# A change to a kernel

A Trainium2 kernel in Tile for eight cores. Each change is traced through the code before it is run; then its result is given, and at the end why.

## The inputs

From the reference program:

~~~python
D_MODEL = 1024
BATCH = 1
SEQ = 1024
DEPTH = 1
HEAD_DIM = 64
GRID_W = 64
NA_HEADS = 8
NA_KH_MAX = 8
NA_KW = 16
NA_QCB = NA_KW
NA_SPAN = 2 * NA_KW
SW_HEADS = 8
SW_KV_HEADS = 2
SW_WINDOW = 128
SW_BLOCK = 128
T5_BUCKETS = 32
T5_MAX_DIST = 128
FFN_HIDDEN = -(-8 * D_MODEL // (3 * 256)) * 256
A_W = NA_HEADS * HEAD_DIM
B_QW = SW_HEADS * HEAD_DIM
B_KVW = SW_KV_HEADS * HEAD_DIM
IN_WIDTHS = [A_W, A_W, A_W, B_QW, B_KVW, B_KVW, D_MODEL, D_MODEL]
IN_WIDTH = sum(IN_WIDTHS)
IN_SPLITS = list(np.cumsum(IN_WIDTHS)[:-1])
RMS_EPS = 1e-6
NEG_INF = -1e30
kernel_name = "hybrid_natten_swa_gated_encoder_block"
_drawn_inputs = setup_float32
def setup_float32(seed: int = 0) -> dict:
    key = jax.random.key(0)
    ks = jax.random.split(key, 18)
    f32 = jnp.float32
    def w(k, shape, fan_in):
        return jax.random.normal(k, shape, f32) * fan_in ** -0.5
    def gain(k, shape):
        return 1.0 + 0.05 * jax.random.normal(k, shape, f32)
    return {
        "x": jax.random.normal(ks[0], (BATCH, SEQ, D_MODEL), f32),
        "norm_mix": gain(ks[1], (DEPTH, D_MODEL)),
        "w_in": w(ks[2], (DEPTH, D_MODEL, IN_WIDTH), D_MODEL),
        "q_norm_a": gain(ks[3], (DEPTH, HEAD_DIM)),
        "k_norm_a": gain(ks[4], (DEPTH, HEAD_DIM)),
        "rpb_a": 0.1 * jax.random.normal(ks[5], (DEPTH, 2 * NA_KH_MAX - 1, 2 * NA_KW - 1, NA_HEADS), f32),
        "q_norm_b": gain(ks[6], (DEPTH, HEAD_DIM)),
        "k_norm_b": gain(ks[7], (DEPTH, HEAD_DIM)),
        "sink_b": 1.0 + 0.5 * jax.random.normal(ks[8], (DEPTH, SW_HEADS), f32),
        "t5_table": 0.1 * jax.random.normal(ks[9], (T5_BUCKETS, SW_HEADS), f32),
        "w_branch_a": w(ks[10], (DEPTH, A_W, D_MODEL), A_W),
        "w_branch_b": w(ks[11], (DEPTH, B_QW, D_MODEL), B_QW),
        "w_out": w(ks[12], (DEPTH, D_MODEL, D_MODEL), D_MODEL),
        "norm_ffn": gain(ks[13], (DEPTH, D_MODEL)),
        "w_gate": w(ks[14], (DEPTH, D_MODEL, FFN_HIDDEN), D_MODEL),
        "w_up": w(ks[15], (DEPTH, D_MODEL, FFN_HIDDEN), D_MODEL),
        "w_down": w(ks[16], (DEPTH, FFN_HIDDEN, D_MODEL), FFN_HIDDEN),
    }
def setup_float32(seed=0):
    import zlib
    import numpy as np
    out = dict(_drawn_inputs(seed))
    spreads = {}
    factors = {'norm_mix': 5.489,
     'q_norm_a': 8.0,
     'k_norm_a': 8.0,
     'rpb_a': 6.878,
     'q_norm_b': 8.0,
     'k_norm_b': 8.0,
     'sink_b': 8.0,
     't5_table': 8.0,
     'norm_ffn': 6.508}
    for name, (base, spread) in spreads.items():
        noise = np.random.default_rng([zlib.crc32(name.encode()), seed]).standard_normal(out[name].shape)
        drawn = base * np.exp(spread * noise) if base else spread * noise
        out[name] = __import__('jax').numpy.asarray(drawn.astype(out[name].dtype))
    for name, factor in factors.items():
        out[name] = (out[name] * factor).astype(out[name].dtype)
    return out
def setup_inputs():
    return {k: jnp.asarray(v).astype(jnp.bfloat16) for k, v in setup_float32(0).items()}
~~~

## The kernel

This version passes the check below.

~~~python
import numpy as np
import ml_dtypes
import concourse.bass as bass
from concourse import mybir
BF = mybir.dt.bfloat16
F16 = mybir.dt.float16
F32 = mybir.dt.float32
AF = mybir.ActivationFunctionType
ALU = mybir.AluOpType
AX = mybir.AxisListType
ALL = ("core_a", "core_b", "hbm")
GROUPS = [list(range(8))]
NEG = -1e30
EPS = 1e-6
SPAN = [0, 8, 24, 32]
TYPE = [0, 1, 1, 2]
NRING = 24
def input_shard_spec():
    return {
        "x": (None, ALL, None),
        "rpb_a": (None, None, None, ALL),
        "sink_b": (None, ALL),
        "t5_table": (None, ALL),
    }
def _t5_onehot():
    rel = np.arange(-128, 129)
    half, max_exact = 16, 8
    ret = (rel > 0).astype(np.int32) * half
    n = np.abs(rel)
    large = max_exact + (np.log(np.maximum(n, 1) / max_exact) / np.log(128 / max_exact) * (half - max_exact)).astype(np.int32)
    large = np.minimum(large, half - 1)
    bucket = ret + np.where(n < max_exact, n, large)
    oh = np.zeros((33, 512), np.float32)
    oh[32] = NEG
    for i, b in enumerate(bucket):
        oh[b, 127 + i] = 1.0
        oh[32, 127 + i] = 0.0
    return oh.astype(ml_dtypes.bfloat16)
def kernel(tc, ins, outs):
    nc = tc.nc
    ET = mybir.EngineType
    pid = nc.partition_id()
    out = outs[0][0]
    x = ins["x"][0]
    w_in = ins["w_in"][0]
    c_onehot = nc.inline_tensor(_t5_onehot(), name="c_onehot")
    c_neg = nc.inline_tensor(np.full((16, 3 * 15 * 32), NEG, np.float32).astype(ml_dtypes.bfloat16), name="c_neg")
    c_ident = nc.inline_tensor(np.eye(128, dtype=np.float16), name="c_ident")
    sel_np = np.zeros((2, 64, 4, 2, 32), np.float32)
    for j in range(4):
        for r in range(2):
            for c in range(32):
                sel_np[r, SPAN[j] + c, j, r, c] = 1.0
    cb_np = np.concatenate([np.eye(128), np.eye(128)[::-1], sel_np.reshape(128, 256)], axis=1)
    c_b = nc.inline_tensor(cb_np.astype(ml_dtypes.bfloat16), name="c_b")
    rskew = nc.dram_tensor("rskew", [3, 16, 15, 32], BF)
    tbrow = nc.dram_tensor("tbrow", [1, 512], BF)
    with tc.sbuf_pool(name="const", bufs=1) as cp, \
         tc.sbuf_pool(name="work", bufs=2) as wp, \
         tc.sbuf_pool(name="ring", bufs=1) as rp, \
         tc.psum_pool(name="ps", bufs=1) as pp, \
         tc.manual_schedule(engines={ET.PE, ET.Activation, ET.DVE, ET.Pool, ET.SP}):
        def ps(tag, shape=(128, 512), dt=F32):
            return pp.tile(list(shape), dt, tag=tag, bufs=2, name="ps_" + tag)
        def f32t():
            return wp.tile([128, 512], F32, tag="f4", bufs=4, name="f4")
        nc.scalar.preload_act_table_set("natural_log_exp_and_others")
        x_own = cp.tile([128, 1024], BF, name="x_own")
        nc.sync.dma_start(out=x_own[:], in_=x)
        wv = w_in.rearrange("(k p) c -> p k c", p=128)
        kv = pid // 4
        wq = [cp.tile([128, 8, 128], BF, name=f"wq{i}") for i in range(3)]
        for i, offs in enumerate(((pid * 64, pid * 64 + 1536), (pid * 64 + 512, kv * 64 + 2048), (kv * 64 + 2176, pid * 64 + 1024))):
            for h, off in enumerate(offs):
                nc.sync.dma_start(out=wq[i][:, :, h * 64:(h + 1) * 64], in_=wv[:, :, bass.ds(off, 64)])
        ident = cp.tile([128, 128], F16, name="ident")
        nc.scalar.dma_start(out=ident[:], in_=c_ident[:, :])
        g_rows = cp.tile([16, 128], BF, name="g_rows")
        nc.scalar.dma_start(out=g_rows[0:8], in_=ins["norm_mix"][0].rearrange("(k p) -> k p", p=128))
        nc.scalar.dma_start(out=g_rows[8:16], in_=ins["norm_ffn"][0].rearrange("(k p) -> k p", p=128))
        cb = cp.tile([128, 512], BF, name="cb")
        identb, flip, sel = cb[:, 0:128], cb[:, 128:256], cb[:, 256:512].rearrange("p (j c) -> p j c", j=4)
        onehot = cp.tile([33, 512], BF, name="onehot")
        t5 = cp.tile([33, 1], BF, name="t5")
        nc.scalar.dma_start(out=onehot[:], in_=c_onehot[:, :])
        gains = cp.tile([128, 2], BF, name="gains")
        sink = cp.tile([128, 1], BF, name="sink")
        hTo = [cp.tile([128, 2, 128], F16, name=f"hTo{h}") for h in range(4)]
        hT = [cp.tile([128, 8, 2, 128], F16, tag=f"big{h}", name=f"hT{h}") for h in range(4)]
        wgi = rp.tile([128, 8, 256], BF, tag="ring", bufs=NRING, name="wgi")
        with tc.collective(replica_groups=GROUPS, shared_outs=[h[:] for h in hT], sems=4) as cc:
            rt = ins["rpb_a"][0, 0:1, 0:1, 0:1]
            nc.gpsimd.dma_start(out=rskew.ap().rearrange("a b c d -> (a b c d)").rearrange("(p f) -> p f", p=16), in_=c_neg[:, :])
            nc.gpsimd.dma_start(out=t5[0:32], in_=ins["t5_table"][:, :])
            def src(off, ap):
                return bass.AP(tensor=rt.tensor, offset=rt.offset + off, ap=ap)
            def dst(off, ap):
                return bass.AP(tensor=rskew.ap().tensor, offset=off, ap=ap)
            TS = 16 * 480
            nc.gpsimd.dma_start(out=dst(TS, [[481, 16], [32, 15], [1, 16]]), in_=src(7, [[0, 16], [31, 15], [1, 16]]))
            nc.gpsimd.dma_start(out=dst(8 * 480, [[481, 8], [32, 15], [1, 16]]), in_=src(7, [[0, 8], [31, 15], [1, 16]]))
            nc.gpsimd.dma_start(out=dst(2 * TS + 8, [[481, 9], [32, 15], [1, 16]]), in_=src(7, [[0, 9], [31, 15], [1, 16]]))
            nc.gpsimd.dma_start(out=dst(0, [[32, 15], [480, 8], [1, 16]]), in_=src(15, [[31, 15], [-1, 8], [1, 16]]))
            nc.gpsimd.dma_start(out=dst(2 * TS + 9 * 480 + 16, [[32, 15], [480, 7], [1, 16]]), in_=src(6, [[31, 15], [-1, 7], [1, 16]]))
            warm = cp.tile([128, 512], BF, name="warm")
            nc.vector.memset(warm[:], 0.0)
            eps1 = cp.tile([128, 1], F32, name="eps1")
            nc.vector.memset(eps1[:], EPS)
            nc.vector.memset(t5[32:33], 1.0)
            blk64 = cp.tile([128, 128], BF, name="blk64")
            nc.vector.memset(blk64[:], 0.0)
            for h in range(2):
                nc.vector.memset(blk64[h * 64:(h + 1) * 64, h * 64:(h + 1) * 64], 1.0 / 64)
            ones = cp.tile([128, 128], BF, name="ones")
            nc.vector.memset(ones[:], 1.0 / 1024)
            bias_r = cp.tile([128, 2, 3, 384], BF, tag="br", name="bias_r")
            nc.vector.memset(bias_r[:], NEG)
            def warm_up(n):
                for _ in range(n):
                    w_ps = ps("s")
                    nc.tensor.matmul(w_ps[:], lhsT=warm[:, 0:128], rhs=warm[:], start=True, stop=True)
            ss = cp.tile([128, 2], F32, name="ss")
            junk = wp.tile([128, 1024], BF, tag="junk", bufs=1, name="junk")
            nc.scalar.activation(junk[:, 0:512], x_own[:, 0:512], AF.Square, accum_out=ss[:, 0:1])
            nc.vector.tensor_tensor_reduce(out=junk[:, 512:1024], in0=x_own[:, 512:1024], in1=x_own[:, 512:1024], scale=1.0, scalar=0.0,
                                           op0=ALU.mult, op1=ALU.add, accum_out=ss[:, 1:2])
            ssb = cp.tile([128, 1], F32, name="ssb")
            nc.vector.tensor_scalar(out=ssb[:], in0=ss[:, 1:2], scalar1=1.0 / 1024, scalar2=EPS, op0=ALU.mult, op1=ALU.add)
            rx = cp.tile([128, 1], F32, name="rx")
            nc.scalar.activation(rx[:], ss[:, 0:1], AF.Ln, bias=ssb[:], scale=1.0 / 1024)
            nc.scalar.activation(rx[:], rx[:], AF.Exp, scale=-0.5)
            ho = wp.tile([128, 1024], F16, tag="x", bufs=5, name="ho")
            warm_up(8)
            gt_ps = ps("tp", (128, 16), F16)
            g16 = cp.tile([16, 128], F16, name="g16")
            nc.vector.tensor_copy(g16[:], g_rows[:])
            nc.tensor.transpose(gt_ps[:], g16[:], ident[0:16, 0:16])
            gT = cp.tile([128, 16], F16, name="gT")
            nc.vector.tensor_copy(gT[:], gt_ps[:])
            g_mix, g_ffn = gT[:, 0:8], gT[:, 8:16]
            nc.vector.tensor_scalar(out=ho[:, 0:512], in0=x_own[:, 0:512], scalar1=rx[:], scalar2=None, op0=ALU.mult)
            nc.scalar.activation(ho[:, 512:1024], x_own[:, 512:1024], AF.Copy, scale=rx[:])
            sent = []
            for h in range(4):
                if h % 2 == 0:
                    tp = ps("tp", (128, 4, 128), F16)
                    for k in range(4):
                        nc.tensor.transpose(tp[:, k], ho[:, (2 * h + k) * 128:(2 * h + k + 1) * 128], ident[:])
                nc.vector.tensor_tensor(out=hTo[h][:], in0=tp[:, 2 * (h % 2):2 * (h % 2) + 2], in1=g_mix[:, 2 * h:2 * h + 2].unsqueeze(2).to_broadcast([128, 2, 128]), op=ALU.mult)
                d = hT[h][:].rearrange("p r k t -> p r (k t)")
                inc = cc.remote_dma_broadcast_einops(d, hTo[h][:].rearrange("p k t -> p (k t)"), remote_sem=cc.sems[h], repeat="R p f -> S p R f")
                sent.append((d, inc))
            tb_ps = ps("o")
            nc.tensor.matmul(tb_ps[0:1, :], lhsT=t5[:], rhs=onehot[:], start=True, stop=True)
            tb_sb = cp.tile([1, 512], BF, name="tb_sb")
            nc.scalar.copy(tb_sb[:], tb_ps[0:1, :])
            warm_up(5)
            for h, (d, inc) in enumerate(sent):
                cc.wait_inc(cc.sems[h], inc, acquire=[d])
        nc.gpsimd.dma_start(out=tbrow[:, :], in_=tb_sb[:])
        for i, (n, p0) in enumerate((("q_norm_a", 0), ("k_norm_a", 0), ("q_norm_b", 64), ("k_norm_b", 64))):
            nc.gpsimd.dma_start(out=gains[p0:p0 + 64, i % 2:i % 2 + 1], in_=ins[n][0].rearrange("(p o) -> p o", o=1))
        nc.gpsimd.dma_start(out=sink[:], in_=ins["sink_b"][0:1, 0:1].to_broadcast([128, 1]))
        nc.gpsimd.dma_start(out=cb[:], in_=c_b[:, :])
        for r in range(16):
            g, rs = r // 8, min(max(r - 4, 0), 8)
            c0 = (rs - 4 * g) * 32
            p0 = (r - 8 * g) * 16
            nc.sync.dma_start(out=bias_r[p0:p0 + 16, g, :, c0:c0 + 256],
                              in_=dst((rs - r + 7) * 32, [[480, 16], [TS, 3], [1, 256]]))
        bias_f = cp.tile([128, 384], BF, name="bias_f")
        nc.sync.dma_start(out=bias_f[:], in_=bass.AP(tensor=tbrow.ap().tensor, offset=0, ap=[[1, 128], [1, 384]]))
        bias_b = cp.tile([128, 384], BF, name="bias_b")
        gain = cp.tile([128, 1], F32, name="gain")
        nc.vector.scalar_tensor_tensor(out=gain[:], in0=gains[:, 0:1], scalar=-0.125, in1=gains[:, 1:2], op0=ALU.mult, op1=ALU.mult)
        nsink = cp.tile([128, 1], F32, name="nsink")
        nc.vector.tensor_scalar(out=nsink[:], in0=sink[:], scalar1=-1.0, scalar2=None, op0=ALU.mult)
        sb_mid = [cp.tile([128, 385], F32, name=f"sb_mid{i}") for i in range(3)]
        sb_end = [cp.tile([128, 257], F32, name=f"sb_end{i}") for i in range(2)]
        for s in sb_mid:
            nc.vector.tensor_copy(s[:, 384:385], nsink[:])
        for s in sb_end:
            nc.vector.tensor_copy(s[:, 256:257], nsink[:])
        def ring(shape, src_ap, name):
            t_ = rp.tile(shape, BF, tag="ring", bufs=NRING, name=name)
            nc.sync.dma_start(out=t_[:], in_=src_ap)
            return t_
        nc.sync.dma_start(out=wgi[:], in_=wv[:, :, bass.ds(pid * 256 + 2304, 256)])
        wab = []
        wba_v = ins["w_branch_a"][0].rearrange("(h d) n -> d h n", d=64)
        wbb_v = ins["w_branch_b"][0].rearrange("(h d) n -> d h n", d=64)
        for i in range(4):
            t_ = rp.tile([128, 2, 1024], BF, tag="ring", bufs=NRING, name="wab")
            nc.sync.dma_start(out=t_[0:64], in_=wba_v[:, 2 * i:2 * i + 2])
            nc.sync.dma_start(out=t_[64:128], in_=wbb_v[:, 2 * i:2 * i + 2])
            wab.append(t_)
        wo_v = ins["w_out"][0].rearrange("(k p) n -> p k n", p=128)
        wo = [ring([128, 2, 1024], wo_v[:, 2 * i:2 * i + 2], "wo") for i in range(4)]
        wg_v = ins["w_gate"][0].rearrange("(k p) n -> p k n", p=128)
        wu_v = ins["w_up"][0].rearrange("(k p) n -> p k n", p=128)
        wd_v = ins["w_down"][0].rearrange("(k p) n -> p k n", p=128)
        ffn_w = []
        for j in range(11):
            gt = ring([128, 8, 256], wg_v[:, :, j * 256:(j + 1) * 256], "gt")
            ut = ring([128, 8, 256], wu_v[:, :, j * 256:(j + 1) * 256], "ut")
            ffn_w.append((gt, ut))
        dn_w = []
        for hf in range(2):
            for i in range(0, 22, 4):
                n = min(4, 22 - i)
                dn_w.append(ring([128, n, 512], wd_v[:, i:i + n, hf * 512:(hf + 1) * 512], "dn"))
        qT = cp.tile([128, 1024], F16, name="qT")
        kT = cp.tile([128, 1024], F16, name="kT")
        qv = qT[0:64].rearrange("p (g j r c) -> p g j r c", g=2, j=4, r=8)
        kvw = kT[0:64].rearrange("p (r c) -> p r c", c=64)
        v_a = cp.tile([128, 4, 4, 64], BF, name="v_a")
        v_t = cp.tile([128, 8, 128], BF, name="v_t")
        pjs, rss, sqs = {}, {}, {}
        def mm_qk(h, i, ks=range(8)):
            if (h, i) not in pjs:
                pjs[h, i] = ps("o" if (h, i) == (1, 0) else "pj")
            for k in ks:
                nc.tensor.matmul(pjs[h, i][:], lhsT=wq[i][:, k], rhs=hT[k // 2][:, 4 * h:4 * h + 4, k % 2], start=(k == 0), stop=(k == 7))
        def sq_qk(h, i):
            sq = wp.tile([128, 512], BF, tag="sq", bufs=2, name="sq")
            nc.scalar.activation(sq[:], pjs[h, i][:], AF.Square)
            sqs[h, i] = sq
        def ms_qk(h, i):
            ms = ps("s")
            nc.tensor.matmul(ms[:], lhsT=blk64, rhs=sqs[h, i][:], start=True, stop=True)
            ln = f32t()
            nc.scalar.activation(ln[:], ms[:], AF.Ln, bias=eps1[:])
            rs = f32t()
            nc.scalar.activation(rs[:], ln[:], AF.Exp, scale=-0.5)
            rss[h, i] = rs
        def nm_qk(h, i):
            pj, rs = pjs[h, i], rss[h, i]
            if i:
                nc.vector.scalar_tensor_tensor(out=kT[:, h * 512:(h + 1) * 512], in0=pj[:], scalar=gain[:], in1=rs[:], op0=ALU.mult, op1=ALU.mult)
            else:
                nc.vector.tensor_tensor(out=qT[64:128, h * 512:(h + 1) * 512], in0=pj[64:128], in1=rs[64:128], op=ALU.mult)
        def nm_qa(h):
            pj, rs = pjs[h, 0], rss[h, 0]
            nc.vector.tensor_tensor(out=qv[:, h], in0=pj[0:64].rearrange("p (r j c) -> p j r c", r=8, j=4),
                                    in1=rs[0:64].rearrange("p (r j c) -> p j r c", r=8, j=4), op=ALU.mult)
        pvs = {}
        def mm_v(t):
            if t % 4 == 0:
                pvs[0] = ps("o", (128, 4, 128))
            for k in range(8):
                nc.tensor.matmul(pvs[0][:, t % 4], lhsT=hT[k // 2][:, t, k % 2], rhs=wq[2][:, k], start=(k == 0), stop=(k == 7))
            if t % 2:
                nc.scalar.copy(v_t[:, t - 1:t + 1], pvs[0][:, t % 4 - 1:t % 4 + 1])
        def mm_sel(G):
            pv = ps("tp")
            for j in range(4):
                for r2 in range(2):
                    nc.tensor.matmul(pv[r2 * 64:(r2 + 1) * 64, j * 64:(j + 1) * 64], lhsT=sel[:, j], rhs=v_t[:, 2 * G + r2, 64:128],
                                     start=True, stop=True)
            nc.scalar.copy(v_a[:, G], pv[:, 0:256].rearrange("p (j d) -> p j d", d=64))
        OT = cp.tile([128, 8, 128], BF, name="OT")
        OTf = OT[:].rearrange("p s t -> p (s t)")
        blk = {}
        def st_score(kind, n):
            s_ps = ps("s")
            if kind == "a":
                g, j = n // 4, n % 4
                nk = ne = 384
                nc.tensor.matmul(s_ps[:, 0:nk], lhsT=qT[0:64, n * 128:(n + 1) * 128],
                                 rhs=kvw[:, 4 * g:4 * g + nk // 32, SPAN[j]:SPAN[j] + 32], start=True, stop=True)
                s = wp.tile([128, 384], F32, tag="s", bufs=2, name="s")
                bias, init = bias_r[:, g, TYPE[j], 0:nk], 1e30
                vs = [v_a[:, g + c, j] for c in range(3)]
            else:
                lo, hi = max(0, n - 1), min(8, n + 2)
                nk = (hi - lo) * 128
                ne = nk + 1
                b0 = (lo - n + 1) * 128
                nc.tensor.matmul(s_ps[:, 0:nk], lhsT=qT[64:128, n * 128:(n + 1) * 128], rhs=kT[64:128, lo * 128:hi * 128], start=True, stop=True)
                s = sb_end[n // 7] if n in (0, 7) else sb_mid[n % 3]
                bias, init = bias_b[:, b0:b0 + nk], nsink[:]
                vs = [v_t[:, lo + c, 0:64] for c in range(hi - lo)]
            blk[kind, n] = (s_ps, s, bias, init, nk, ne, vs)
        def st_exp(kind, n):
            s_ps, s, bias, init, nk, ne, vs = blk[kind, n]
            m = wp.tile([128, 1], F32, tag="m", bufs=4, name="m")
            nc.vector.tensor_tensor_reduce(out=s[:, 0:nk], in0=s_ps[:, 0:nk], in1=bias, scale=1.0, scalar=init,
                                           op0=ALU.add, op1=ALU.min, accum_out=m[:])
            p = wp.tile([128, 385], F16, tag="p", bufs=2, name="p")
            sm = wp.tile([128, 1], F32, tag="sm", bufs=4, name="sm")
            nc.scalar.activation(p[:, 0:ne], s[:, 0:ne], AF.Exp, bias=m[:], scale=-1.0, accum_out=sm[:])
            blk[kind, n] = [p, nk, vs, sm]
        def st_rec(kind, n):
            sm = blk[kind, n][3]
            rs = wp.tile([128, 1], F32, tag="rs", bufs=4, name="rs")
            nc.vector.reciprocal(rs[:], sm[:])
            blk[kind, n][3] = rs
        def st_norm(kind, n):
            p, nk, vs, rs = blk[kind, n]
            pn = wp.tile([128, 384], F16, tag="pn", bufs=2, name="pn")
            nc.vector.tensor_scalar(out=pn[:, 0:nk], in0=p[:, 0:nk], scalar1=rs[:], scalar2=None, op0=ALU.mult)
            blk[kind, n] = [pn, nk, vs]
        def st_pt(kind, n):
            pn, nk, vs = blk[kind, n]
            tp = ps("tp", (128, 3, 128), F16)
            pT = wp.tile([128, 3, 128], F16, tag="pT", bufs=3, name="pT")
            w = nk // 128
            for c in range(w):
                nc.tensor.transpose(tp[:, c], pn[:, c * 128:(c + 1) * 128], ident[:])
            blk[kind, n] += [pT, tp]
        def st_ev(kind, n):
            pn, nk, vs, pT, tp = blk[kind, n]
            w = nk // 128
            if n % 2:
                nc.scalar.copy(pT[:, 0:w], tp[:, 0:w])
            else:
                nc.vector.tensor_copy(pT[:, 0:w], tp[:, 0:w])
        o_of = {}
        def st_o(kind, n):
            pn, nk, vs, pT, tp = blk[kind, n]
            h = n // 4
            if n % 4 == 0:
                o_of[kind] = ps("o")
            o = o_of[kind][0:64] if kind == "a" else o_of[kind][64:128]
            for c, v in enumerate(vs):
                nc.tensor.matmul(o[:, (n % 4) * 128:(n % 4 + 1) * 128], lhsT=v, rhs=pT[:, c], start=(c == 0), stop=(c == len(vs) - 1))
        def st_ot(kind, n):
            h = n // 4
            o = o_of[kind][0:64] if kind == "a" else o_of[kind][64:128]
            if n % 2:
                n0 = n % 4 - 1
                if kind == "a":
                    nc.vector.tensor_copy(OTf[0:64, h * 512:(h + 1) * 512].rearrange("p (r j c) -> p j r c", r=8, j=4)[:, n0:n0 + 2],
                                          o.rearrange("p (j r c) -> p j r c", j=4, r=8)[:, n0:n0 + 2])
                else:
                    nc.scalar.copy(OTf[64:128, (n - 1) * 128:(n + 1) * 128], o[:, n0 * 128:(n0 + 2) * 128])
        egs = [cp.tile([128, 8, 128], F16, name=f"egs{i}") for i in range(2)]
        eg = cp.tile([128, 2, 8, 128], F16, name="eg")
        gp_of = {}
        def st_gate(q):
            u, k = q // 8, q % 8
            i, h = u // 2, u % 2
            if k == 0:
                gp_of[0] = ps("pj")
            nc.tensor.matmul(gp_of[0][:], lhsT=wgi[:, k, i * 128:(i + 1) * 128], rhs=hT[k // 2][:, 4 * h:4 * h + 4, k % 2], start=(k == 0), stop=(k == 7))
            if k == 7:
                nc.scalar.activation(egs[i][:, 4 * h:4 * h + 4], gp_of[0][:].rearrange("p (s t) -> p s t", s=4), AF.Tanh, scale=0.5)
        def send_gate(i):
            d = eg[:, i]
            with tc.collective(replica_groups=GROUPS, shared_outs=[d], sems=1) as cc:
                inc = cc.remote_dma_broadcast_einops(d, egs[i][:], remote_sem=cc.sems[0], rearrange="R p S t -> S p R t")
                cc.wait_inc(cc.sems[0], inc, acquire=[d])
        for p in range(4):
            for h, i in ((0, 0), (0, 1), (1, 0)):
                mm_qk(h, i, (2 * p, 2 * p + 1))
        sq_qk(0, 0)
        sq_qk(0, 1)
        sq_qk(1, 0)
        mm_v(0)
        mm_v(1)
        ms_qk(0, 0)
        ms_qk(0, 1)
        nm_qk(0, 0)
        nm_qa(0)
        nm_qk(0, 1)
        mm_v(2)
        mm_v(3)
        bb_ps = ps("tp")
        nc.tensor.matmul(bb_ps[:, 0:384], lhsT=flip, rhs=bias_f[:], start=True, stop=True)
        nc.vector.tensor_scalar(out=bias_b[:], in0=bb_ps[:, 0:384], scalar1=-1.0, scalar2=None, op0=ALU.mult)
        ms_qk(1, 0)
        nm_qk(1, 0)
        nm_qa(1)
        mm_qk(1, 1)
        sq_qk(1, 1)
        order = [("b", i) for i in range(4)] + [("a", i) for i in range(4)] + [("b", i) for i in range(4, 8)] + [("a", i) for i in range(4, 8)]
        gq = [0]
        def fill(n):
            if n == 0:
                mm_v(4)
                ms_qk(1, 1)
                mm_v(5)
            elif n == 1:
                nm_qk(1, 1)
                for g in range(2):
                    nc.vector.tensor_scalar(out=bias_r[:, g], in0=bias_r[:, g], scalar1=-1.0, scalar2=None, op0=ALU.mult)
                mm_v(6)
            elif n == 2:
                mm_v(7)
                mm_sel(0)
            elif n == 3:
                for G in range(1, 4):
                    mm_sel(G)
            else:
                for _ in range(3):
                    if gq[0] < 32:
                        st_gate(gq[0])
                        gq[0] += 1
        st_score(*order[0])
        for n in range(18):
            if n < 16:
                st_exp(*order[n])
            if 0 <= n - 1 < 16:
                st_rec(*order[n - 1])
            if 0 <= n - 2 < 16:
                st_ev(*order[n - 2])
            if 0 <= n - 1 < 16:
                st_norm(*order[n - 1])
                st_pt(*order[n - 1])
            if n < 15:
                st_score(*order[n + 1])
            if 0 <= n - 3 < 16:
                st_ot(*order[n - 3])
            if 0 <= n - 2 < 16:
                st_o(*order[n - 2])
            fill(n)
            if n == 11:
                send_gate(0)
            if n == 15:
                send_gate(1)
        st_ot(*order[15])
        orecv = wp.tile([128, 8, 128], BF, tag="x", bufs=5, name="orecv")
        with tc.collective(replica_groups=GROUPS, shared_outs=[orecv[:]], sems=1) as cc:
            (recv,) = cc.sems
            inc = cc.remote_dma_broadcast_einops(orecv[:], OT[:], remote_sem=recv, rearrange="R p S t -> S p R t")
            cc.wait_inc(recv, inc, acquire=[orecv[:]])
        warm_up(5)
        nc.scalar.preload_act_table_set("natural_log_exp_and_others")
        yT = wp.tile([128, 8, 128], BF, tag="x", bufs=5, name="yT")
        f = lambda a: a.rearrange("p i t -> p (i t)")
        for hf in range(2):
            pa_ = ps("pj", (128, 4, 128))
            pb_ = ps("s", (128, 4, 128))
            for i in range(4):
                c = hf * 4 + (0, 2, 1, 3)[i]
                for r in range(8):
                    nc.tensor.matmul(pa_[:, i], lhsT=wab[r // 2][0:64, r % 2, c * 128:(c + 1) * 128], rhs=orecv[0:64, r], start=(r == 0), stop=(r == 7))
                    nc.tensor.matmul(pb_[:, i], lhsT=wab[r // 2][64:128, r % 2, c * 128:(c + 1) * 128], rhs=orecv[64:128, r], start=(r == 0), stop=(r == 7))
            ya, yb = f32t(), f32t()
            nc.vector.scalar_tensor_tensor(out=ya[:].rearrange("p (i t) -> p i t", i=2), in0=eg[:, :, 2 * hf:2 * hf + 2].rearrange("p i r t -> p i (r t)"), scalar=1.0, in1=pa_[:].rearrange("p (i r) t -> p i (r t)", i=2), op0=ALU.add, op1=ALU.mult)
            nc.vector.scalar_tensor_tensor(out=yb[:].rearrange("p (i t) -> p i t", i=2), in0=eg[:, :, 4 + 2 * hf:6 + 2 * hf].rearrange("p i r t -> p i (r t)"), scalar=1.0, in1=pb_[:].rearrange("p (i r) t -> p i (r t)", i=2), op0=ALU.add, op1=ALU.mult)
            nc.vector.tensor_tensor(out=f(yT[:, hf * 4:hf * 4 + 4]), in0=ya[:], in1=yb[:], op=ALU.add)
        x2 = cp.tile([128, 1024], F32, tag="br", name="x2")
        x2b = wp.tile([128, 1024], BF, tag="x", bufs=5, name="x2b")
        h2T = wp.tile([128, 8, 128], BF, tag="x", bufs=5, name="h2T")
        sqT = wp.tile([128, 8, 128], BF, tag="x", bufs=5, name="sqT")
        po = [ps("o") for _ in range(2)]
        for ks in (range(4), range(4, 8)):
            for hf in range(2):
                for k in ks:
                    nc.tensor.matmul(po[hf][:], lhsT=yT[:, k - k % 4 + (0, 2, 1, 3)[k % 4]], rhs=wo[k // 2][:, k % 2, hf * 512:(hf + 1) * 512], start=(k == 0), stop=(k == 7))
        def resid(o, hf):
            nc.vector.scalar_tensor_tensor(out=o[:, hf * 512:(hf + 1) * 512], in0=po[hf][:], scalar=0.5, in1=x_own[:, hf * 512:(hf + 1) * 512], op0=ALU.mult, op1=ALU.add)
        resid(x2b, 0)
        resid(x2b, 1)
        for hf in range(2):
            tp = ps("tp", (128, 4, 128), BF)
            for k in range(4):
                nc.tensor.transpose(tp[:, k], x2b[:, hf * 512 + k * 128:hf * 512 + (k + 1) * 128], identb)
            nc.vector.tensor_tensor(out=h2T[:, hf * 4:hf * 4 + 4], in0=tp[:], in1=g_ffn[:, hf * 4:hf * 4 + 4].unsqueeze(2).to_broadcast([128, 4, 128]), op=ALU.mult)
            nc.scalar.activation(sqT[:, hf * 4:hf * 4 + 4], tp[:], AF.Square)
        resid(x2, 0)
        resid(x2, 1)
        rB = cp.tile([128, 128], F32, name="rB")
        def row_scale():
            ms = ps("tp")
            for k in range(8):
                nc.tensor.matmul(ms[:, 0:128], lhsT=ones, rhs=sqT[:, k], start=(k == 0), stop=(k == 7))
            lnB = cp.tile([128, 128], F32, name="lnB")
            nc.scalar.activation(lnB[:], ms[:, 0:128], AF.Ln, bias=eps1[:])
            nc.scalar.activation(rB[:], lnB[:], AF.Exp, scale=-0.5)
            nc.scalar.preload_act_table(AF.Silu)
        us = cp.tile([128, 22, 128], BF, name="us")
        for j in range(11):
            pg = ps("pj" if j % 2 else "s", (128, 4, 128))
            for wi, wt in enumerate(ffn_w[j]):
                for i in range(2):
                    for k in range(8):
                        nc.tensor.matmul(pg[:, wi * 2 + i], lhsT=wt[:, k, i * 128:(i + 1) * 128], rhs=h2T[:, k], start=(k == 0), stop=(k == 7))
            if j == 0:
                row_scale()
            gu = f32t()
            g4 = gu[:].rearrange("p (i t) -> p i t", i=4)
            nc.vector.tensor_tensor(out=g4, in0=pg[:], in1=rB[:].unsqueeze(1).to_broadcast([128, 4, 128]), op=ALU.mult)
            sl = wp.tile([128, 2, 128], F32, tag="sl", bufs=2, name="sl")
            nc.scalar.activation(sl[:], g4[:, 0:2], AF.Silu)
            nc.vector.tensor_tensor(out=us[:, 2 * j:2 * j + 2], in0=g4[:, 2:4], in1=sl[:], op=ALU.mult)
        every = [cp.tile([128, 8, 256], BF, tag=f"big{i}", name="every") for i in range(4)]
        ov = out.rearrange("(r p) f -> p r f", p=128)
        with tc.collective(replica_groups=GROUPS, shared_outs=[e[:] for e in every], sems=4) as cc:
            incs = []
            for i in range(4):
                acc = ps("o" if i < 2 else "tp")
                w0, hf = i % 2 * 256, i // 2
                for k in range(22):
                    nc.tensor.matmul(acc[:, 0:256], lhsT=us[:, k], rhs=dn_w[hf * 6 + k // 4][:, k % 4, w0:w0 + 256], start=(k == 0), stop=(k == 21))
                res = cp.tile([128, 256], BF, name=f"res{i}")
                nc.vector.tensor_tensor(out=res[:], in0=acc[:, 0:256], in1=x2[:, i * 256:(i + 1) * 256], op=ALU.add)
                incs.append(cc.remote_dma_broadcast_einops(every[i][:], res[:], remote_sem=cc.sems[i], repeat="R p f -> S p R f"))
            for i in range(4):
                cc.wait_inc(cc.sems[i], incs[i], acquire=[every[i][:]])
        for i in range(4):
            nc.scalar.dma_start(out=ov[:, :, i * 256:(i + 1) * 256], in_=every[i][:])
~~~

## The check

Each version is built for the chip and then run in the instruction-level simulator with its race detector on. The run must end, and the outputs must be finite and agree with the reference within bounds. A version can fail by a data race, a semaphore race, a deadlock, NaN or inf, wrong values, a read of memory that it has not written, or a refusal by the build. The simulator fills memory that was never written with NaN and refuses most reads of bytes that still belong to an earlier tile. Tile gives a tile its slot at its first write; tiles of one tag take their slots in the order in which the code first writes them, while other ready work may be reordered; a deadlock over slots is found when the kernel is built.

## Change 1, to the kernel above

~~~diff
--- before.py
+++ after.py
@@ -71,8 +71,21 @@
         kv = pid // 4
         wq = [cp.tile([128, 8, 128], BF, name=f"wq{i}") for i in range(3)]
         for i, offs in enumerate(((pid * 64, pid * 64 + 1536), (pid * 64 + 512, kv * 64 + 2048), (kv * 64 + 2176, pid * 64 + 1024))):
+            if i == 2:
+                rt = ins["rpb_a"][0, 0:1, 0:1, 0:1]
+                def src(off, ap):
+                    return bass.AP(tensor=rt.tensor, offset=rt.offset + off, ap=ap)
+                def dst(off, ap):
+                    return bass.AP(tensor=rskew.ap().tensor, offset=off, ap=ap)
+                TS = 16 * 480
+                nc.sync.dma_start(out=dst(TS, [[481, 16], [32, 15], [1, 16]]), in_=src(7, [[0, 16], [31, 15], [1, 16]]))
+                nc.sync.dma_start(out=dst(8 * 480, [[481, 8], [32, 15], [1, 16]]), in_=src(7, [[0, 8], [31, 15], [1, 16]]))
+                nc.sync.dma_start(out=dst(2 * TS + 8, [[481, 9], [32, 15], [1, 16]]), in_=src(7, [[0, 9], [31, 15], [1, 16]]))
+                nc.sync.dma_start(out=dst(0, [[32, 15], [480, 8], [1, 16]]), in_=src(15, [[31, 15], [-1, 8], [1, 16]]))
+                nc.sync.dma_start(out=dst(2 * TS + 9 * 480 + 16, [[32, 15], [480, 7], [1, 16]]), in_=src(6, [[31, 15], [-1, 7], [1, 16]]))
             for h, off in enumerate(offs):
                 nc.sync.dma_start(out=wq[i][:, :, h * 64:(h + 1) * 64], in_=wv[:, :, bass.ds(off, 64)])
+        nc.scalar.dma_start(out=rskew.ap().rearrange("a b c d -> (a b c d)").rearrange("(p f) -> p f", p=16), in_=c_neg[:, :])
         ident = cp.tile([128, 128], F16, name="ident")
         nc.scalar.dma_start(out=ident[:], in_=c_ident[:, :])
         g_rows = cp.tile([16, 128], BF, name="g_rows")
@@ -89,19 +102,7 @@
         hT = [cp.tile([128, 8, 2, 128], F16, tag=f"big{h}", name=f"hT{h}") for h in range(4)]
         wgi = rp.tile([128, 8, 256], BF, tag="ring", bufs=NRING, name="wgi")
         with tc.collective(replica_groups=GROUPS, shared_outs=[h[:] for h in hT], sems=4) as cc:
-            rt = ins["rpb_a"][0, 0:1, 0:1, 0:1]
-            nc.gpsimd.dma_start(out=rskew.ap().rearrange("a b c d -> (a b c d)").rearrange("(p f) -> p f", p=16), in_=c_neg[:, :])
             nc.gpsimd.dma_start(out=t5[0:32], in_=ins["t5_table"][:, :])
-            def src(off, ap):
-                return bass.AP(tensor=rt.tensor, offset=rt.offset + off, ap=ap)
-            def dst(off, ap):
-                return bass.AP(tensor=rskew.ap().tensor, offset=off, ap=ap)
-            TS = 16 * 480
-            nc.gpsimd.dma_start(out=dst(TS, [[481, 16], [32, 15], [1, 16]]), in_=src(7, [[0, 16], [31, 15], [1, 16]]))
-            nc.gpsimd.dma_start(out=dst(8 * 480, [[481, 8], [32, 15], [1, 16]]), in_=src(7, [[0, 8], [31, 15], [1, 16]]))
-            nc.gpsimd.dma_start(out=dst(2 * TS + 8, [[481, 9], [32, 15], [1, 16]]), in_=src(7, [[0, 9], [31, 15], [1, 16]]))
-            nc.gpsimd.dma_start(out=dst(0, [[32, 15], [480, 8], [1, 16]]), in_=src(15, [[31, 15], [-1, 8], [1, 16]]))
-            nc.gpsimd.dma_start(out=dst(2 * TS + 9 * 480 + 16, [[32, 15], [480, 7], [1, 16]]), in_=src(6, [[31, 15], [-1, 7], [1, 16]]))
             warm = cp.tile([128, 512], BF, name="warm")
             nc.vector.memset(warm[:], 0.0)
             eps1 = cp.tile([128, 1], F32, name="eps1")
@@ -162,14 +163,15 @@
             nc.gpsimd.dma_start(out=gains[p0:p0 + 64, i % 2:i % 2 + 1], in_=ins[n][0].rearrange("(p o) -> p o", o=1))
         nc.gpsimd.dma_start(out=sink[:], in_=ins["sink_b"][0:1, 0:1].to_broadcast([128, 1]))
         nc.gpsimd.dma_start(out=cb[:], in_=c_b[:, :])
+        bias_f = cp.tile([128, 384], BF, name="bias_f")
         for r in range(16):
+            if r == 8:
+                nc.sync.dma_start(out=bias_f[:], in_=bass.AP(tensor=tbrow.ap().tensor, offset=0, ap=[[1, 128], [1, 384]]))
             g, rs = r // 8, min(max(r - 4, 0), 8)
             c0 = (rs - 4 * g) * 32
             p0 = (r - 8 * g) * 16
             nc.sync.dma_start(out=bias_r[p0:p0 + 16, g, :, c0:c0 + 256],
                               in_=dst((rs - r + 7) * 32, [[480, 16], [TS, 3], [1, 256]]))
-        bias_f = cp.tile([128, 384], BF, name="bias_f")
-        nc.sync.dma_start(out=bias_f[:], in_=bass.AP(tensor=tbrow.ap().tensor, offset=0, ap=[[1, 128], [1, 384]]))
         bias_b = cp.tile([128, 384], BF, name="bias_b")
         gain = cp.tile([128, 1], F32, name="gain")
         nc.vector.scalar_tensor_tensor(out=gain[:], in0=gains[:, 0:1], scalar=-0.125, in1=gains[:, 1:2], op0=ALU.mult, op1=ALU.mult)
@@ -398,6 +400,8 @@
                         gq[0] += 1
         st_score(*order[0])
         for n in range(18):
+            if n < 15:
+                st_score(*order[n + 1])
             if n < 16:
                 st_exp(*order[n])
             if 0 <= n - 1 < 16:
@@ -407,8 +411,6 @@
             if 0 <= n - 1 < 16:
                 st_norm(*order[n - 1])
                 st_pt(*order[n - 1])
-            if n < 15:
-                st_score(*order[n + 1])
             if 0 <= n - 3 < 16:
                 st_ot(*order[n - 3])
             if 0 <= n - 2 < 16:
~~~

### Trace

1. The diff, hunk by hunk.
   - Weight loop: at `i == 2` the five scatters into DRAM `rskew` (with `rt`, `src`, `dst`, `TS`) move to `nc.sync`. After the loop, the fill of `rskew` from `c_neg` is issued on `nc.scalar`.
   - Collective block: the old fill and the five scatters leave the `nc.gpsimd` queue.
   - Bias loads: the load of `bias_f` from `tbrow` moves from after the 16-trip loop to its trip `r == 8`.
   - Block loop: `st_score(*order[n + 1])` moves from after `st_pt` to before `st_exp(*order[n])`. It touches PSUM tag "s" (bufs=2), `qT` and `kT`.

2. Names first. `src`, `dst`, `rt` and `TS` are now bound inside `if i == 2`, in kernel scope. The loop reaches i = 2, so the later `dst((rs - r + 7) * 32, ...)` and `TS` in the bias loads resolve. `rskew` and `c_neg` are made above both uses.

3. Legality on the new queues. Source and destination are both BF, so there is no cast, no accumulate and no transpose. The Trainium skill (DMA page) ties only cast and accumulate to the GpSimd queue, so plain copies from SP or ACT are allowed. The first scatter has 16*15 = 240 runs of 16 elements, far below 65,535 descriptors per engine.

4. Which access to `rskew` comes last? Before: fill, five scatters, then reads by `bias_r`. After: five scatters, fill, then reads. The fill's `rskew.ap().rearrange("a b c d -> (a b c d)")` covers 3*16*15*32 = 23,040 elements, and `c_neg` is `[16, 3 * 15 * 32]` = 16*1440 = 23,040. The fill therefore overwrites the whole tensor, including every scattered byte.

5. Could the two queues race instead? The scatters are on SP and the fill on ACT, and these two different queues alone order nothing between them. Tile records RAW, WAR and WAW dependences in program order and generates the semaphores. Fill and scatters overlap in one DRAM tensor, so the fill waits for the scatters, and the sync loads of `bias_r` wait for the fill. The order is fixed, and it is the wrong one: the last writer of every element is the fill.

6. What `bias_r` holds. It is memset to `NEG`, then each of the 16 trips writes `[16, 3, 256]` from `rskew`. For r = 0: rs = 0, offset 7*32 = 224, all fill values. For r = 8: rs = 4, g = 1, c0 = (4 - 4)*32 = 0, fill values. For r = 15: rs = 8, c0 = 128, the same. All 2*3*384 columns hold -1e30 in bf16. `fill(1)` multiplies by -1.0, giving +1e30 in bf16 everywhere.

7. Is the result merely a uniform softmax, finite but wrong? That needs the exact value. 2^99 is 6.338253e29, and 1e30 divided by it is 1.57772. In 128ths, 0.57772 is 73.95, which rounds to 74, so bf16 holds 1.578125*2^99, about 1.000256e30. That is larger than 1e30.

8. Through `st_exp` for kind "a", first met as order[4] = ("a", 0). `init` is `1e30` as an fp32 immediate. `s = s_ps + bias`: fp32 spacing there is about 7.6e22, so the score vanishes and every s is 1.000256e30. The reduction is `op1=ALU.min` started from `scalar=init`. Kind "b" relies on that same start value, as it passes `nsink[:]` there. So m = min(1e30, 1.000256e30) = 1e30, below every s.

9. `nc.scalar.activation(p..., AF.Exp, bias=m[:], scale=-1.0, accum_out=sm[:])` forms 1e30 - 1.000256e30, about -2.6e26. Exp of that is 0 in all 384 columns, and `ne` is 384 for "a", with no sink column. So sm = 0. `st_rec` takes `nc.vector.reciprocal` of 0, which is inf. `st_norm` multiplies 0 by inf, and `pn` becomes NaN. In the earlier version each row had real scores in its window, so m was a real score and sm at least about 1.

10. Where it goes: `st_pt`, `st_ev`, `st_o` and `st_ot` carry NaN into `OTf[0:64]`. `orecv` broadcasts it, `pa_` contracts over it, and `yT`, `x2` and the output follow. All eight "a" blocks are affected.

11. The hoisted score. At trip 1, `st_score` of block 2 is issued before `st_exp` of block 1. The sequence of tag "s" is score 0, score 1, the `ms` of `ms_qk(1, 1)` in `fill(0)`, score 2. Under rotation score 2 takes score 1's slot and PE waits for `st_exp` of block 1 on VectorE. That instruction needs only score 1 and `bias_b`, both ahead of score 2, so no cycle forms. Middle trip 7: score 8 takes the slot of score 6 or 7, whose readers precede or do not depend on score 8. Last, n = 14 issues score 15, and n = 15 issues none.

12. Do the scores read written columns? order[2] = ("b", 2), issued in trip 1, reads `kT` columns 128 to 512, all in the first half. order[3] = ("b", 3), issued in trip 2, reads up to 640, which `nm_qk(1, 1)` wrote in `fill(1)`. Block ("a", 0), issued in trip 3, reads 384 columns within the first 768, also written. The `s` tiles of pool `wp` are first written in `st_exp`, whose order is unchanged.

13. `bias_f`: `tbrow` is written on `nc.gpsimd` before the loop, and the flip matmul reads `bias_f` later, so writer and reader keep their order.

14. Weighing. The fill after the scatters is certain on every schedule. Its effect would be finite but wrong if bf16(1e30) were at most 1e30. It is above, so the row sum is zero, and NaN is expected at the first "a" block. The score hoist and the `bias_f` move look sound. The forecast is NaN, with wrong values as second choice.

Verdict before the run: it produces NaN or inf (chance of passing: 2 in 100).

### Result

The version produced NaN or inf.

~~~text
concourse.bass_interp.WorkerFailure: Worker process crashed during simulation: 1 (exit code 1), 2 (exit code 1), 3 (exit code 1), 4 (exit code 1), 5 (exit code 1), 6 (exit code 1), 7 (exit code 1), 8 (exit code 1)
Worker 1 raised bass_rust.NonfiniteError: rs_665 has 128 nonfinite elements, 100%
(The other workers' errors are in this exception's `raised`, and on stderr.)
~~~

## Trying a fix

Steps 4 to 9 found this fault. `rs_665` is the `[128, 1]` tile of `st_rec`, and its 128 nonfinite elements are the reciprocals of the zero row sums in step 9. A repair must put the `c_neg` fill ahead of the five scatters; it can stay on `nc.scalar`.

~~~diff
--- before.py
+++ after.py
@@ -70,4 +70,5 @@
         wv = w_in.rearrange("(k p) c -> p k c", p=128)
         kv = pid // 4
+        nc.scalar.dma_start(out=rskew.ap().rearrange("a b c d -> (a b c d)").rearrange("(p f) -> p f", p=16), in_=c_neg[:, :])
         wq = [cp.tile([128, 8, 128], BF, name=f"wq{i}") for i in range(3)]
         for i, offs in enumerate(((pid * 64, pid * 64 + 1536), (pid * 64 + 512, kv * 64 + 2048), (kv * 64 + 2176, pid * 64 + 1024))):
@@ -86,5 +87,4 @@
             for h, off in enumerate(offs):
                 nc.sync.dma_start(out=wq[i][:, :, h * 64:(h + 1) * 64], in_=wv[:, :, bass.ds(off, 64)])
-        nc.scalar.dma_start(out=rskew.ap().rearrange("a b c d -> (a b c d)").rearrange("(p f) -> p f", p=16), in_=c_neg[:, :])
         ident = cp.tile([128, 128], F16, name="ident")
         nc.scalar.dma_start(out=ident[:], in_=c_ident[:, :])
~~~

The fill now comes first in program order, so each overlapping scatter on `nc.sync` waits for it and the windows keep real biases. The scalar fill waits for nothing on SP, so no cycle forms. No space is added. The remaining risk lies in the hoisted scores: score 2 waits for `st_exp` of block 1, which needs only score 1 and `bias_b`, both issued earlier. That makes a pass likely. Chance of passing: 92 in 100.

The patched version passed the check.

The run confirms the cure: the fill precedes the five scatters and stays on `nc.scalar`. The patched version was not run on a chip. The score hoist and `bias_f` move passed with the patch, but no run tested either alone. The forecast says that `st_exp` of block 1 "needs only score 1 and `bias_b`"; it also reads `nsink[:]`, likewise written earlier.

## Why change 1 failed

The deciding rule is Tile's: overlapping accesses keep program order, so the last writer in the code determines what is read. Before the change the fill stood ahead of the scatters, and Tile's waits kept it there; sharing the `nc.gpsimd` queue alone would not have ordered one write after another.

On a chip the same harm follows, though not run: the position biases are erased by the code's own order, whatever the checker tests for.

The trace in hindsight. The forecast was right. Step 4 decided it by finding the fill as last writer of all 23,040 elements, and steps 7 to 9 told inf or NaN from merely wrong values.

Two points were inference. Step 8 took `scalar=init` to be the start value of the minimum by analogy with `nsink[:]`. The result supports it: without that start, m would equal every `s`, sm would be 384 and its reciprocal finite. Step 5 relied on Tile ordering accesses to a DRAM tensor; no race was reported in either run, which agrees.

The score hoist of step 11 and the `bias_f` move of step 13 stand unchanged in the patched version, so that check found no fault in them.

To carry over. When a background fill and the partial writes over it move to other DMA queues, check which comes last in program order, since Tile keeps that order even when it erases the data. Where a mask constant is stored in bf16 and compared with an fp32 one, compute the rounded value.
